# A change to a kernel

A Trainium2 kernel in raw Bass. Each change is traced through the code before it is run; then its result is given, and at the end why.

## The inputs

From the reference program:

~~~python
D_MODEL = 1024
BATCH = 1
SEQ = 256
DEPTH = 1
N_HEADS = 8
N_KV = 2
HEAD_DIM = 64
HPG = N_HEADS // N_KV
NSA_WIDTH = N_HEADS * HEAD_DIM
KV_WIDTH = N_KV * HEAD_DIM
ROPE_DIM = HEAD_DIM // 4
ROPE_THETA = 500000.0
CMP_BLOCK = 32
CMP_STRIDE = 16
SLC_BLOCK = 64
N_SLC = 16
WINDOW = 512
Q_BLOCK = 128
PHI_HIDDEN = 256
N_BRANCH = 3
LRU_WIDTH = D_MODEL
LRU_BLOCKS = 8
LRU_BD = LRU_WIDTH // LRU_BLOCKS
LRU_C = 8.0
CONV_W = 4
D_FF = 4 * D_MODEL
EPS = 1e-6
NEG = -1e30
FORCE_SCORE = 1e4
COL_WIDTHS = (NSA_WIDTH,) + (KV_WIDTH,) * 6 + (N_BRANCH * N_HEADS, LRU_WIDTH, LRU_WIDTH, 2 * D_MODEL)
IN_COLS = sum(COL_WIDTHS)
DEPTH_2 = 2
D_FF_2 = 2816
D_MIX = D_MODEL
N_KV_HEADS = 2
GROUP = N_HEADS // N_KV_HEADS
ATTN_W = N_HEADS * HEAD_DIM
KV_W = N_KV_HEADS * HEAD_DIM
CONV_CH = D_MIX - ATTN_W
CONV_WIDTH = 31
WINDOW_2 = 128
BLOCK = 128
ROT_DIM = HEAD_DIM // 4
PLE_DIM = 256
IN_W = ATTN_W + 2 * KV_W + 2 * CONV_CH
_drawn_inputs = setup_inputs
def setup_inputs(seed=0):
    out = dict(first_inputs(seed))
    for name, value in second_inputs(seed + 1).items():
        if name != "x":
            out[name + "_2"] = value
    return out
def setup_inputs(seed=0):
    import zlib
    import numpy as np
    out = dict(_drawn_inputs(seed))
    spreads = {}
    factors = {'norm1_w': 6.987,
     'q_norm_w': 8.0,
     'k_norm_w': 8.0,
     'phi_k_pos': 8.0,
     'phi_v_pos': 64.0,
     'conv_b': 3.979,
     'lru_ba': 22.187,
     'lru_bx': 8.0,
     'norm2_w': 3.159,
     'ffn1_norm_2': 8.0,
     'mix_norm_2': 3.561,
     'sinks_2': 44.008,
     'conv_ln_g_2': 37.936,
     'conv_ln_b_2': 43.544,
     'attn_out_norm_2': 46.048,
     'conv_out_norm_2': 48.432,
     'ffn2_norm_2': 8.0,
     'ple_norm_2': 59.728,
     'final_norm_2': 8.677,
     'conv_b_2': 8.0}
    for name, (base, spread) in spreads.items():
        noise = np.random.default_rng([zlib.crc32(name.encode()), seed]).standard_normal(out[name].shape)
        drawn = base * np.exp(spread * noise) if base else spread * noise
        out[name] = __import__('jax').numpy.asarray(drawn.astype(out[name].dtype))
    for name, factor in factors.items():
        out[name] = (out[name] * factor).astype(out[name].dtype)
    return out
~~~

## The kernel

This version passes the check below. Parts that the changes do not touch are left out, as marked.

~~~python
from contextlib import ExitStack
import numpy as np
import concourse.bass as bass
from concourse import mybir
F32 = mybir.dt.float32
F32R = mybir.dt.float32r
I32 = mybir.dt.int32
ALU = mybir.AluOpType
ACT = mybir.ActivationFunctionType
AX_X = mybir.AxisListType.X
P = 128
S = 256
TT = S // P
D = 1024
KD = D // P
# ... lines 16 to 18 left out
NEG = -1e30
HEADS, HD, KV = 8, 64, 2
PAIRS = HEADS // 2
ROT = HD // 4
HALF = ROT // 2
THETA = 500000.0
CMP_BLOCK, CMP_STRIDE = 32, 16
NCMP = (S - CMP_BLOCK) // CMP_STRIDE + 1
ROWS_C = KV * NCMP
KPHI = CMP_BLOCK * HD // P
PHI = 256
TAPS1 = 4
FF1 = 4096
KF1 = FF1 // P
OFF_KV, OFF_KW, OFF_XR, OFF_YR, OFF_GM = 512, 1024, 1304, 2328, 3352
W_KW = OFF_XR - OFF_KW
LAYERS = 2
FF2 = 2816
KF2 = FF2 // P
TAPS2 = 31
CONV = 512
KC = CONV // P
QUAD = P // KC
PHI_PART = P // QUAD
# ... lines 43 to 48 stand in the diff
KPLE = PLE // P
HALFW = COLS // 2
UPS = FF2 // HALFW
STAGE, SPLIT = 8, 4
SBUF_FIRST, LINE = 16512, 512
V1 = dict(norm1=0, norm2=8, conv_w=16, conv_b=48, ba=56, bx=64, lam=72, pos_k=80, pos_v=96)
NV1 = 112
V2 = dict(ffn1=0, mix=8, ffn2=16, attn=24, conv=28, conv_b=32, ln_g=36, ln_b=40)
NV2 = 44
STATS = dict(rstd=0, attn=TT, ple=2 * TT, e=4 * TT, half=5 * TT, q=7 * TT, conv=8 * TT, warm=9 * TT, last=11 * TT, ffn=14 * TT, norm=15 * TT)
C_STATS = 16 * TT
C_ID, C_EPS, C_M1, C_M2, C_ROPE, C_ROPEC, C_CMASK, C_ROWOK, C_INV, C_SEL, C_SELM, C_FOLD, C_END = np.cumsum(
    [0, P, 1, S, S, TT * 2 * ROT, 2 * ROT, TT * NCMP, TT, HALF, HEADS * NCMP, HEADS, QUAD]).tolist()
C_EARLY = C_M1
class Count:
    def __init__(self, const, terms=()):
        self.const, self.terms = const, [t for t in terms if t[0] is not None and t[1]]
    def __add__(self, n):
        return Count(self.const + n, self.terms)
    def slot(self, n):
        assert all(c % n == 0 for _, c in self.terms)
        return self.const % n
    def lap(self, n):
        assert all(c % n == 0 for _, c in self.terms)
        return Count(self.const // n, [(r, c // n) for r, c in self.terms])
    def value(self, times=1):
        v = self.const * times
        for r, c in self.terms:
            v = r * (c * times) + v
        return v
def wait(eng, sem, count, times=1):
    v = count.value(times)
    if not isinstance(v, int) or v > 0:
        eng.wait_ge(sem, v)
# ... lines 83 to 149 left out
    def link(self, ins):
        self.after(self.note(ins))
# ... lines 152 to 181 left out
def build(nc, a, consts, out, layers=LAYERS):
    ctx = ExitStack()
    with ctx:
# ... lines 185 to 201 left out
        taps2 = sb("taps2", [P, LAYERS, 2 * KC * TAP_PAIRS])
        taps_late = sb("taps_late", [P, LAYERS, LATE * KC])
# ... lines 204 to 215 left out
        x_hi = sb("x_hi", [P, KD, S], F32R)
        x_lo = sb("x_lo", [P, KD, S], F32R)
        h = sb("h", [P, TT, D])
        xs = sb("xs", [P, TT, D])
        rawt = xs[0:TAPS2 * KC, 1, 0:LAYERS * P].rearrange("p (l n) -> p l n", l=LAYERS)
        ang = xs[:, 0, 0:3 * TT * HALF].rearrange("p (i t f) -> p i t f", i=3, t=TT)
        x_rt, th, raw1, raw2, gate, x2, diag = overlay(
# ... lines 223 to 225 left out
            [("diag", [P, 2 * KC, PAIRS_PE, QUAD])])
# ... lines 227 to 272 left out
        y = sb("y", [P, KC, S], stack=mix2)
# ... lines 274 to 278 left out
        ysq = sm2[:, 0, :].rearrange("p (n s) -> p n s", n=KC)
# ... lines 280 to 295 left out
        u_t = sb("u_t", [P, 2 * KC, TAPS2 - 1 + S], stack=lay)
# ... lines 297 to 310 left out
        turns = ctx.enter_context(nc.psum_tensor("turns", [P, 2, 512], F32))
        turn = [turns[:, i, :] for i in range(2)]
# ... lines 313 to 388 left out
        s_in_place = sem("s_in_place")
        s_group_sum = sem("s_group_sum")
        s_norm_cols = sem("s_norm_cols")
        s_shifted = sem("s_shifted")
# ... lines 393 to 431 left out
        def evacuated(eng, name, layer=None):
            n = CHUNKS.at(name, 0, layer)
            wait(eng, acc_free[n.slot(2)], n.lap(2) + 1)
        def turn_read(eng, name, k, layer=None):
            n = TURNS.at(name, k, layer)
            wait(eng, turn_free[n.slot(2)], n.lap(2) + 1)
        def wide_sides(name, i, layer=None):
            d = CHUNKS.at(name, 0, layer).slot(2)
            return (acc[d], pair) if i % 2 == 0 else (acc[1 - d], turns)
        def wide_done(eng, name, i, layer=None, step=None):
# ... lines 442 to 446 left out
        def turns_read(eng, name, count, layer=None):
            for k in range(max(0, count - 2), count):
                turn_read(eng, name, k, layer)
        def shifted_pairs(half, blocks, bank):
            for c in blocks:
                for k in range(2):
                    for i in range(2):
                        quad, at = 2 * k + i, TAPS2 - 1 - i
                        yield (u_t[quad * QUAD:(quad + 1) * QUAD, half * KC + c, at:at + S],
                               bank[c * QUAD:(c + 1) * QUAD, k * S:(k + 1) * S])
# ... lines 457 to 591 left out
        def _(act):
            def split(name, layer=None, step=None, per_step=0, k=0, units=None):
                for i in units if units is not None else range(N_UNITS[name]):
                    n = UNITS.at(name, i + k, layer, step, per_step)
                    wait(act, landed[n.slot(STAGE)], n.lap(STAGE) + 1, 16)
                    if n.const >= SPLIT:
                        wait(act, unit_used, n + (1 - SPLIT))
                    t, w = tiles_of(name), width(name)
                    act.activation(w_hi[:, n.slot(SPLIT), 0:t, 0:w], stage[:, n.slot(STAGE), 0:t, 0:w],
                                   ACT.Copy).then_inc(hi_done, 1)
# ... lines 602 to 647 left out
            def turned_hi(dst, name, k, gain=None, layer=None, step=None, per_step=0, at=None):
                n = TURNS.at(name, k, layer, step, per_step)
                wait(act, turn_done, n + 1)
                bank = turn[n.slot(2)][:, :].rearrange("p (k s) -> p k s", k=2)
# ... lines 652 to 658 left out
            def turned_copy(dst, name, k, layer=None):
                n = TURNS.at(name, k, layer)
                wait(act, turn_done, n + 1)
                act.activation(dst, turn[n.slot(2)][:, :].rearrange("p (k s) -> p k s", k=2),
# ... lines 663 to 673 left out
            def joint_exps_t(name, m, s, probs, layer=None):
                for i in range(2):
                    n = TURNS.at(f"{name}{m}t", i, layer)
                    wait(act, turn_done, n + 1)
                    act.activation(probs[:, s, i * COLS:(i + 1) * COLS], turn[n.slot(2)][:, :],
# ... lines 679 to 695 left out
            for i in range(U):
                turned_hi(x_hi, "norm1", i, gain)
# ... lines 698 to 725 left out
            for k in range(2):
                n = TURNS.at("z", k)
                wait(act, turn_done, n + 1)
                bank = turn[n.slot(2)][:, :].rearrange("p (k s) -> p k s", k=2)
# ... lines 730 to 738 left out
            def lru_gate(which, k):
# ... lines 740 to 742 left out
                for m in range(2):
                    f = 2 * k + m
                    ins = act.activation(dst[:, f, :], turn[n.slot(2)][:, m * S:(m + 1) * S], ACT.Sigmoid,
# ... lines 746 to 810 left out
            act.activation(ghid_t[:, :, :],
                           turn[n.slot(2)][:, 0:4 * QUAD].rearrange("p (k s) -> p k s", k=4)[:, :, 0:ROWS_C],
# ... lines 813 to 850 left out
            act.activation(pc_t[:, :], turn[n.slot(2)][0:HEADS * NCMP, 0:S], ACT.Copy).then_inc(turn_free[n.slot(2)], 1)
# ... lines 852 to 889 left out
            for k in range(2):
                turned_hi(x_hi, "merged", k)
            split("nsa1")
            split("o0", units=range(3))
            for k in range(2, 4):
                turned_hi(x_hi, "merged", k)
# ... lines 896 to 938 left out
            def swiglu(f, after, layer, ahead=0):
# ... lines 940 to 953 left out
                act.activation(r_cols[:, :], turn[n.slot(2)][:, 0:S], ACT.Copy).then_inc(turn_free[n.slot(2)], 1)
# ... lines 955 to 976 left out
            def mix_boundary():
                rms_boundary("La_dn1", "Lmix", x_hi, vec2[:, layer, V2["mix"]:V2["mix"] + KD], "Lq", "La_dn", layer)
            def raw_boundary():
                split("Lb_dn1", layer, units=range(6))
                for k in (0, 1):
                    turned_hi(x_hi, "Lraw", k, None, layer)
                split("Lb_dn1", layer, units=range(6, N_UNITS["Lb_dn1"]))
                split("Lgate0", layer, units=range(3))
                for k in (2, 3):
                    turned_hi(x_hi, "Lraw", k, None, layer)
# ... lines 987 to 990 left out
            def embedding_squares(c):
                evacuated(act, f"Lple{c}", layer)
                for t in range(TT):
                    act.activation(hid2[:, t, :, :].rearrange("p t n -> p (t n)"), e_ple[:, t, c * COLS:(c + 1) * COLS],
                                   ACT.Square, scale=1.0 / D ** 0.5,
                                   accum_out=stat[:, STATS["ple"] + c * TT + t:STATS["ple"] + c * TT + t + 1]).then_inc(s_ple, 1)
            def warm(i):
                return stat[:, STATS["warm"] + i:STATS["warm"] + i + 1]
            for layer in range(layers):
# ... lines 1000 to 1024 left out
                split("Lca", layer, units=range(1, 2))
                joint_exps_t("Latt", 0, 0, pt2, layer)
                joint_exps("Latt", 1, 1, sm2, negm2, dsum2, layer, esink2)
                n = TURNS.at("Latt0v", 0, layer)
                wait(act, turn_done, n + 1)
                act.activation(mixt2[:, :, 0:P], turn[n.slot(2)][:, :].rearrange("p (n q) -> p n q", q=P),
                               ACT.Copy).then_inc(turn_free[n.slot(2)], 1)
                split("Lca", layer, units=range(2, 3))
                joint_exps_t("Latt", 1, 1, pt2, layer)
                joint_exps("Latt", 2, 0, sm2, negm2, dsum2, layer, esink2)
                n = TURNS.at("Latt1v", 0, layer)
                wait(act, turn_done, n + 1)
                act.activation(mixt2[:, 0:2, P:S], turn[n.slot(2)][:, 0:2 * P].rearrange("p (n q) -> p n q", q=P),
                               ACT.Copy).then_inc(turn_free[n.slot(2)], 1)
                split("Lca", layer, units=range(3, U))
                split("Lple0", layer)
                joint_exps_t("Latt", 2, 0, pt2, layer)
                b = chunk_done("Lcg", layer)
                rows_scaled(lambda t: sig[:, t, :], lambda t: acc[b][:, t, :], ACT.Sigmoid).then_inc(acc_free[b], 1)
                split("Lple1", layer)
                split("Lout_a0", layer, units=[0])
                act.wait_ge(s_zero, 3)
                for k in range(2):
                    if k == 1:
# ... lines 1049 to 1055 stand in the diff
                act.activation(att_sq, mixt2[:, :, :].rearrange("p n q -> p (n q)"), ACT.Square).then_inc(s_sqattn, 1)
                for k in range(2):
                    for p in (2 * k, 2 * k + 1):
                        at = V2["attn"] + p
                        ins = act.activation(x_hi[:, p, :], mixt2[:, p, :], ACT.Copy, scale=vec2[:, layer, at:at + 1])
                    ins.then_inc(s_mixhi, 1)
# ... lines 1062 to 1068 stand in the diff
                    act.activation(ysq[:, pair_of, :], y[:, pair_of, :], ACT.Square).then_inc(s_ysq, 1)
                rows = stat[:, STATS["attn"]:STATS["attn"] + TT]
# ... lines 1071 to 1076 stand in the diff
                wait(act, score_done, SCORES.at("Lsum", 2, layer))
                act.activation(stat[:, STATS["norm"]:STATS["norm"] + TT], score[:, 0:TT], ACT.Sqrt,
                               bias=eps).then_inc(score_free, 1)
                act.activation(warm(2), eps, ACT.Silu)
                split("Lout_c0", layer, units=[1])
                def silu_rows(n):
                    wait(act, s_yn, Count(n // 2 + 1, [(layer, 2)]))
                    act.activation(y[:, n, :], y[:, n, :], ACT.Silu, scale=vec2[:, layer, V2["ln_g"] + n:V2["ln_g"] + n + 1],
                                   bias=vec2[:, layer, V2["ln_b"] + n:V2["ln_b"] + n + 1]).then_inc(s_silu, 1)
                def rows_hi(n):
                    wait(act, s_silu, Count(n + 1, [(layer, KC)]))
# ... lines 1088 to 1095 stand in the diff
                rows_hi(2)
                group_squares(0, s_silu, Count(2, [(layer, KC)]))
                rows_hi(3)
                group_squares(1, s_silu, Count(4, [(layer, KC)]))
                split("Lout_c1", layer, units=[0])
                act.activation(warm(3), eps, ACT.Sqrt)
                wait(act, score_done, SCORES.at("Lsum", 4, layer))
                act.activation(stat[:, STATS["conv"]:STATS["conv"] + TT], score[:, 0:TT], ACT.Sqrt,
                               bias=eps).then_inc(score_free, 1)
                split("Lout_c1", layer, units=[1])
                embedding_squares(1)
                rms_boundary("Lout_c1", "Lb_norm", x2_hi, vec2[:, layer, V2["ffn2"]:V2["ffn2"] + KD], "Lb_up0", "Lout_c", layer, 2)
                root(stat[:, STATS["e"]:STATS["e"] + TT], "Lple", bias=eps, layer=layer)
                swiglu("b", raw_boundary, layer)
                split("Lgate1", layer, units=range(3))
                act.activation(warm(0), eps, ACT.Sigmoid)
                if layer + 1 == layers:
                    split("Lgate1", layer, units=[3])
                b = chunk_done("Lgate0", layer)
                act.activation(sig[:, :, :], acc[b][:, :, :], ACT.Sigmoid).then_inc(s_sigs, 1)
                if layer + 1 < layers:
                    split("Lgate1", layer, units=[3])
                if layer + 1 < layers:
                    split("La_up0", layer + 1, units=[0])
# ... lines 1120 to 1154 left out
        def _(dve):
            chain = Chain(dve, dve_chain)
            link, note, after = chain.link, chain.note, chain.after
            def split(name, layer=None, step=None, per_step=0, k=0, units=None):
                for i in units if units is not None else range(N_UNITS[name]):
                    n = UNITS.at(name, i + k, layer, step, per_step)
                    wait(dve, hi_done, n + 1)
                    t, w = tiles_of(name), width(name)
                    dve.tensor_tensor(w_lo[:, n.slot(SPLIT), 0:t, 0:w], stage[:, n.slot(STAGE), 0:t, 0:w],
                                      w_hi[:, n.slot(SPLIT), 0:t, 0:w].bitcast(F32), ALU.subtract).then_inc(lo_done, 1)
# ... lines 1165 to 1196 left out
            def turned_lo(hi, lo, name, k, gain=None, layer=None, step=None, per_step=0, at=None):
                n = TURNS.at(name, k, layer, step, per_step)
                wait(dve, turn_hi, HI_TURNS.at(name, k + 1, layer, step, per_step))
                bank = turn[n.slot(2)][:, :].rearrange("p (k s) -> p k s", k=2)
# ... lines 1201 to 1213 left out
            def add_residual(name, c, scale, layer=None):
# ... lines 1215 to 1224 left out
                dve.sem_inc(s_h, 1)
            def rotate(x, table, tmp, x1_x2, between=lambda i: None):
# ... lines 1227 to 1229 left out
                between(0)
# ... lines 1231 to 1233 left out
                between(1)
# ... lines 1235 to 1237 left out
            def rotate_heads(first, end, table, qk=qk, ropet=ropet, between=lambda i: None):
# ... lines 1239 to 1241 left out
                return rotate(x, part, [ropet[:, :, first:end, 0:HALF], ropet[:, :, first:end, HALF:ROT]],
                              (x[:, :, :, 0:HALF], x[:, :, :, HALF:ROT]), between)
            def joint_maxima(name, m, s, exps, mask, neg, layer=None, of_sink=None, halfway=lambda: None):
# ... lines 1245 to 1261 left out
                if of_sink is None:
                    dve.sem_inc(s_negm, 1)
# ... lines 1264 to 1287 left out
            def mixed_in(name, m, mixed, layer=None):
                n = TURNS.at(f"{name}{m}v", 0, layer)
                wait(dve, turn_done, n + 1)
                if m == 0:
                    dst, src = mixed[:, :, 0:P], turn[n.slot(2)][:, :].rearrange("p (n q) -> p n q", q=P)
                else:
                    dst = mixed[:, 2 * (m - 1):2 * m, P:S]
                    src = turn[n.slot(2)][:, 0:2 * P].rearrange("p (n q) -> p n q", q=P)
# ... lines 1296 to 1300 left out
            def vector_in(k, plan, done, free, bank, dst, cols):
# ... lines 1302 to 1304 left out
                dve.sem_inc(s_vec, 1)
# ... lines 1306 to 1315 left out
            for i in range(U):
                turned_lo(x_hi, x_lo, "norm1", i, gain)
# ... lines 1318 to 1391 left out
            def lru_out(k):
# ... lines 1393 to 1396 left out
                dve.tensor_tensor(xk, turn[n.slot(2)][:, :].rearrange("p (k s) -> p k s", k=2), xk,
# ... lines 1398 to 1443 left out
            rotate_heads(0, 12, ct[:, C_ROPE:C_ROPE + TT * 2 * ROT].rearrange("p (t r) -> p t r", t=TT),
                         between=beside_rotation).then_inc(s_qk, 1)
# ... lines 1446 to 1463 left out
            dve.tensor_copy(kvc[:, :, :], turn[n.slot(2)][0:ROWS_C, 0:2 * HD].rearrange("p (i d) -> p i d", i=2)).then_inc(
# ... lines 1465 to 1475 left out
            dve.tensor_tensor(vb[:, :, :], turn[n.slot(2)][0:HEADS * NCMP, 0:HD].unsqueeze(1).to_broadcast([HEADS * NCMP, HEADS, HD]),
# ... lines 1477 to 1489 left out
            def compressed_keys():
# ... lines 1491 to 1493 left out
                for i in range(2):
                    ins = dve.tensor_copy(kb[i * HD:(i + 1) * HD, :, i, :],
                                          turn[n.slot(2)][i * HD:(i + 1) * HD, 0:ROWS_C].rearrange("p (g n) -> p g n", g=KV))
# ... lines 1497 to 1503 left out
            bank = turn[n.slot(2)]
# ... lines 1505 to 1547 left out
            for k in range(2):
# ... lines 1549 to 1551 left out
                dve.tensor_tensor(dst, dst, turn[n.slot(2)][:, :].rearrange("p (n q) -> p n q", q=S),
# ... lines 1553 to 1581 left out
            dve.sem_inc(s_mixo, 1)
# ... lines 1583 to 1603 left out
            for k in range(2):
                turned_lo(x_hi, x_lo, "merged", k)
# ... lines 1606 to 1609 left out
            for k in range(2, 4):
                turned_lo(x_hi, x_lo, "merged", k)
# ... lines 1612 to 1654 left out
            taps_to = taps2[:, :, :].rearrange("p l (h c j) -> p l h c j", h=2, c=KC)
            for c in range(KC):
                for quad in range(KC):
# ... lines 1658 to 1661 left out
            dve.tensor_copy(taps_late[:, :, :], by_row[:, :, 2 * PAIRS_PE * KC:TAPS2 * KC]).then_inc(score_free, 1)
            link(dve.tensor_reduce(quad_ident, ident.rearrange("p (q m) -> p m q", q=KC), AX_X, ALU.add))
# ... lines 1664 to 1684 left out
            def swiglu(f, layer, between=lambda i: None, ahead=0):
# ... lines 1686 to 1727 left out
                dve.sem_inc(acc_free[CHUNKS.at(f"L{f}_up0", 0, layer).slot(2)], 1)
                after(half_r)
                for i in range(U, N_UNITS[f"L{f}_dn0"]):
# ... lines 1731 to 1733 left out
                    between(i)
# ... lines 1735 to 1743 left out
            dve.sem_inc(acc_free[b], 1)
            for layer in range(layers):
# ... lines 1746 to 1751 left out
                def diagonals(i):
                    if i == U:
                        wait(dve, unit_used, UNITS.at(f"La_up{UPS - 1}", U, layer))
                    if i in (U, U + 3):
                        for n in range(KC) if i == U else range(KC, 2 * KC):
# ... lines 1757 to 1763 left out
                rms_boundary(["La_dn0", "La_dn1"], "Lmix", x_hi, x_lo, vec2[:, layer, V2["mix"]:V2["mix"] + KD], "Lq", layer, "ffn")
# ... lines 1765 to 1780 left out
                dve.wait_ge(s_neg_sinks, layer + 1)
                joint_maxima("Latt", 0, 0, sm2, 1, negm2, layer, esink2)
                split("Lca", layer, units=range(1))
                joint_weights("Latt", 0, 0, sm2, dsum2, coef2, None, layer, esink2)
                split("Lca", layer, units=range(1, 2))
                joint_maxima("Latt", 1, 1, sm2, 1, negm2, layer, esink2)
                joint_weights("Latt", 1, 1, sm2, dsum2, coef2, None, layer, esink2)
                split("Lca", layer, units=range(2, 3))
                joint_maxima("Latt", 2, 0, sm2, 1, negm2, layer, esink2)
                joint_weights("Latt", 2, 0, sm2, dsum2, coef2, None, layer, esink2)
                split("Lca", layer, units=range(3, U))
                split("Lple0", layer)
                evacuated(dve, "Lcg", layer)
                for t in range(TT):
                    ins = dve.tensor_scalar(sig[:, t, :], sig[:, t, :], stat[:, t:t + 1], None, ALU.mult)
                link(ins)
                b = chunk_done("Lca", layer)
                dve.tensor_tensor(u[:, :, :], acc[b][:, :, :], sig[:, :, :], ALU.mult).then_inc(acc_free[b], 1)
                split("Lple1", layer)
                mixed_in("Latt", 2, mixt2, layer)
                for m in (1, 2):
                    turn_read(dve, f"Latt{m}v", 0, layer)
                dve.sem_inc(s_mixo, 1)
                dve.wait_ge(s_zero, 3)
# ... lines 1805 to 1815 stand in the diff
                        for k in range(2):
                            f = 2 * k + half
                            at = (LATE - 1 - back) * KC + f
                            w, rows = taps_late[:, layer, at:at + 1], bank[:, k * S:(k + 1) * S - back]
                            if back == 0:
                                bias = vec2[:, layer, V2["conv_b"] + f:V2["conv_b"] + f + 1]
                                ins = dve.tensor_scalar(y_late[:, f, :], rows, w, bias, ALU.mult, ALU.add)
                            else:
                                ins = dve.scalar_tensor_tensor(y_late[:, f, back:S], rows, w, y_late[:, f, back:S],
                                                               ALU.mult, ALU.add)
                        if back < LATE - 1:
                            link(ins)
                    ins.then_inc(s_late_taps, 1)
                    wait(dve, s_late_taps, Count(half + 1, [(layer, 2)]))
# ... lines 1830 to 1837 stand in the diff
                        at = V2["attn"] + p
                        ins = dve.scalar_tensor_tensor(x_lo[:, p, :], mixt2[:, p, :], vec2[:, layer, at:at + 1],
                                                       x_hi[:, p, :].bitcast(F32), ALU.mult, ALU.subtract)
                    ins.then_inc(s_mixlo, 1)
                split("Lout_a1", layer, units=range(1))
                wait(dve, s_conv, Count(1, [(layer, 1)]))
                for k in range(2):
                    of = slice(2 * k, 2 * k + 2)
                    dve.tensor_tensor(y[:, of, :], pair[:, k, :].rearrange("p (n s) -> p n s", s=S), y_late[:, of, :],
                                      ALU.add).then_inc(s_yin, 1)
                def sum_groups(src, half):
                    return note(dve.tensor_tensor(group_sums[:, half, :], src[:, 2 * half, :], src[:, 2 * half + 1, :],
                                                  ALU.add))
                def sum_halves(summed):
                    after(summed)
                    dve.tensor_tensor(all_sums, group_sums[:, 0, :], group_sums[:, 1, :], ALU.add).then_inc(s_group_sum, 1)
                wait(dve, s_yin, Count(2, [(layer, 2)]))
                summed = note(dve.tensor_tensor(group_sums[:, :, :], y[:, 0:2, :], y[:, 2:4, :], ALU.add))
                sum_halves(summed)
                split("Lout_a1", layer, units=range(1, 2))
                at = STATS["attn"]
                wait(dve, s_rattn, Count(1, [(layer, 1)]))
                dve.sem_inc(turn_free[TURNS.at("Lrows", 0, layer).slot(2)], 1)
                attn_factors = note(dve.reciprocal(stat[:, at:at + TT], stat[:, at:at + TT]))
# ... lines 1862 to 1868 left out
                dve.sem_inc(score_free, 1)
# ... lines 1870 to 1877 left out
                add_residual("Lout_a0", 0, stat[:, at:at + TT], layer)
# ... lines 1879 to 1884 left out
                dve.sem_inc(score_free, 1)
                for n in range(KC):
                    wait(dve, s_convhi, Count(n + 1, [(layer, KC)]))
                    dve.scalar_tensor_tensor(x_lo[:, 4 + n, :], y[:, n, :], vec2[:, layer, V2["conv"] + n:V2["conv"] + n + 1],
                                             x_hi[:, 4 + n, :].bitcast(F32), ALU.mult, ALU.subtract).then_inc(s_convlo, 1)
# ... lines 1890 to 1895 left out
                add_residual("Lout_a1", 1, stat[:, at:at + TT], layer)
# ... lines 1897 to 1922 left out
                for k in (0, 1):
                    turned_lo(x_hi, x_lo, "Lraw", k, None, layer)
# ... lines 1925 to 1928 left out
                for k in (2, 3):
                    turned_lo(x_hi, x_lo, "Lraw", k, None, layer)
# ... lines 1931 to 1947 left out
                dve.sem_inc(acc_free[CHUNKS.at("Lgate0", 0, layer).slot(2)], 1)
# ... lines 1949 to 1958 left out
                if layer + 1 < layers:
# ... lines 1960 to 1962 left out
                    dve.sem_inc(acc_free[CHUNKS.at("Lgate1", 0, layer).slot(2)], 1)
# ... lines 1964 to 1967 left out
            wait(dve, s_h, RESIDUAL.at("Lgate", 2, layers - 1))
            normed(slice(COLS, D), top).then_inc(s_normed, 1)
            dve.wait_ge(s_last, 2)
            dve.tensor_reduce(stat[:, 0:1], parts[:, 0:1, 0:2], AX_X, ALU.add).then_inc(s_row_sum, 1)
            left, right = slice(COLS, COLS + HALFW), slice(COLS + HALFW, D)
            gated_residual(left, 2, low)
            wait(dve, s_h, RESIDUAL.at("Lgate", 3, layers - 1))
            normed(left, low).then_inc(s_normed, 1)
            dve.wait_ge(s_last, 3)
            part = stat[:, at + 2 * TT + 1:at + 2 * TT + 2]
            dve.tensor_reduce(part, parts[:, 1:2, 0:2], AX_X, ALU.add).then_inc(s_row_sum, 1)
            gated_residual(right, 3, low)
            wait(dve, s_h, RESIDUAL.at("Lgate", 4, layers - 1))
            dve.wait_ge(s_row_sum, 2)
            dve.tensor_tensor_reduce(sm2[:, 1, right], h[:, 1, right], h[:, 1, right], scale=1.0 / D, scalar=part,
                                     op0=ALU.mult, op1=ALU.add, accum_out=stat[:, 1:2]).then_inc(s_row_sum, 1)
            dve.wait_ge(s_row_root, 1)
            dve.reciprocal(stat[:, 0:TT], stat[:, 0:TT]).then_inc(s_row_scale, 1)
            dve.wait_ge(s_row_scale, 1)
            dve.scalar_tensor_tensor(xs[:, 1, right], h[:, 1, right], stat[:, 1:2], gn[:, right], ALU.mult, ALU.mult)
            dve.wait_ge(s_normed, 3)
            dve.tensor_scalar(xs[:, 1, left], xs[:, 1, left], stat[:, 1:2], None, ALU.mult).then_inc(s_result[1], 1)
            dve.tensor_scalar(xs[:, 0, COLS:], xs[:, 0, COLS:], stat[:, 0:1], None, ALU.mult).then_inc(s_result[0], 1)
# ... lines 1991 to 1997 stand in the diff
                    wait(pe, acc_free[c.slot(2)], c.lap(2))
                last = N_UNITS[name] * tiles - 1
                for i in range(N_UNITS[name]) if units is None else units:
                    n = UNITS.at(name, i + k * N_UNITS[name], layer, step, 2 * N_UNITS[name])
                    for q in range(tiles):
                        kt = i * tiles + q
                        ready(kt)
                        if q == 0:
                            wait(pe, lo_done, n + 1)
                        wh, wl = w_hi[:, n.slot(SPLIT), q, 0:w], w_lo[:, n.slot(SPLIT), q, 0:w]
                        for t in range(TT if bank is None else 1):
                            if bank is None:
                                dst = acc[c.slot(2)][:, t, 0:w]
# ... lines 2011 to 2016 stand in the diff
                    mm.then_inc(unit_used, 1)
            def turned(name, k, pieces, layer=None, step=None, per_step=0):
                n = TURNS.at(name, k, layer, step, per_step)
                if n.const >= 2:
                    wait(pe, turn_free[n.slot(2)], n.lap(2))
                at = 0
                for src in pieces:
                    rows_in, cols_in = src.shape
                    mm = pe.transpose(turn[n.slot(2)][0:cols_in, at:at + rows_in], src, ident[0:rows_in, 0:rows_in])
                    at += rows_in
                mm.then_inc(turn_done, 1)
            def pieces(src, k):
                return [src[:, t, f * P:(f + 1) * P] for f in (2 * k, 2 * k + 1) for t in range(TT)]
            def turn_rows(name, src, count, layer=None):
                for k in range(count):
                    turned(name, k, pieces(src, k), layer)
            def free(plan, sem_free, name, k, layer=None):
                wait(pe, sem_free, plan.at(name, k, layer))
            def joint_scores(name, m, q, keys, kbase, layer=None):
                t, (heads_in, w) = min(m, 1), joint_heads(m)
                per = heads_in // 2
                free(SCORES, score_free, name, m, layer)
                for k in range(per):
# ... lines 2040 to 2049 left out
            def joint_values(name, m, s, probs, v, layer=None):
# ... lines 2051 to 2053 left out
                for x in range(2):
                    g = x if m == 0 else m - 1
                    for i in range(2):
# ... lines 2057 to 2059 left out
                        mm = pe.matmul(turn[n.slot(2)][i * HD:(i + 1) * HD, at:at + 2 * P], v(0 if m == 0 else x, g), src,
# ... lines 2061 to 2075 left out
            def first_unit(i):
# ... lines 2077 to 2081 left out
                for q in range(UNIT_K):
# ... lines 2083 to 2086 left out
                    for t in range(TT):
                        product(q, t, x_hi, w_hi, start=i == 0 and q == 0)
                    if q == 0:
                        turn_read(pe, "norm1", i)
                    for t in range(TT):
                        product(q, t, x_lo, w_hi)
# ... lines 2093 to 2095 left out
                for q in range(UNIT_K):
# ... lines 2097 to 2100 left out
                    for t in range(TT):
                        mm = product(q, t, x_hi, w_lo, stop=i + 1 == U and q + 1 == UNIT_K)
# ... lines 2103 to 2110 left out
            chunk("q", x_hi, x_lo, ready=vectors_in)
# ... lines 2112 to 2115 left out
            chunk("kw", x_hi, x_lo)
            chunk("xr0", x_hi, x_lo)
# ... lines 2118 to 2124 left out
            def fill(name, units):
                chunk(name, x_hi, x_lo, units=units)
            def next_turn(name, k=0, layer=None):
                n = TURNS.at(name, k, layer)
                wait(pe, turn_free[n.slot(2)], n.lap(2))
                return turn[n.slot(2)]
# ... lines 2131 to 2170 left out
            pe.sem_inc(score_done, 1)
# ... lines 2172 to 2280 left out
            chunk("lru0", lru_hi, lru_lo, ready=attention_in)
            pe.wait_ge(s_nsalo, 2)
            chunk("nsa0", nsa_hi, nsa_lo)
            chunk("lru1", lru_hi, lru_lo, ready=merged_first)
            chunk("nsa1", nsa_hi, nsa_lo)
            def first_half(name, residual, last, layer=None):
                def ready(kt):
# ... lines 2288 to 2291 left out
                return ready
            def second_half(name, residual, layer=None, count=2):
                def ready(kt):
# ... lines 2295 to 2300 left out
                return ready
            chunk("o0", x_hi, x_lo, ready=merged_second)
            chunk("o1", x_hi, x_lo, ready=first_half("norm2", "o", "o1"))
            def wide_chunk(name, i, hidden, chunk_slot, others_free, layer=None, step=None, ready=lambda kt: None,
# ... lines 2305 to 2314 left out
                for first in range(0, U, 2):
# ... lines 2316 to 2318 left out
                    for unit, n in both:
                        for q, m in products:
                            kt = unit * UNIT_K + q
                            if m == 0 and i == 0:
                                ready(kt)
# ... lines 2324 to 2336 left out
            def ff_chunk(i, step=None, ready=lambda kt: None):
# ... lines 2338 to 2342 left out
                wide_chunk("f0", i, "ff", "d0", others_free, None, step, ready)
            ff_chunk(0, ready=second_half("norm2", "o"))
# ... lines 2345 to 2348 left out
            def last_ff(kt):
                if kt == 0:
                    wait(pe, s_hid_lo, HIDDEN.at("ff", NF - 1))
                elif kt == 5 * UNIT_K:
                    rows_t = TAPS2 * KC
# ... lines 2354 to 2361 left out
            chunk("d0", f_hi, f_lo, ready=last_ff)
# ... lines 2363 to 2369 left out
            def norm_rest(residual, layer):
                def ready(kt):
# ... lines 2372 to 2377 left out
                return ready
            chunk("d1", f_hi, f_lo, ready=lambda kt: norm_first(kt, 20, RESIDUAL.at("d", 1), 0))
            def swiglu(f, layer, first=lambda kt: None, last=lambda kt: None):
# ... lines 2381 to 2389 left out
                def up_chunk(i, step=None, ready=lambda kt: None, order=range(4)):
                    wide_chunk(f"L{f}_up0", i, f"L{f}_hid", f"L{f}_up0", others_free, layer, step, ready, order)
                factors_in = TURNS.at(f"L{f}_r", 0, layer).slot(2)
                up_chunk(0, ready=first)
# ... lines 2394 to 2402 left out
                        wait(pe, s_hid_lo, HIDDEN.at(f"L{f}_hid", UPS - 2, layer))
                    elif kt == KF2 - 2 * HALFW // P:
                        wait(pe, s_hid_lo, HIDDEN.at(f"L{f}_hid", UPS - 1, layer))
                    elif kt == KF2 - HALFW // P:
                        wait(pe, s_hid_lo, HIDDEN.at(f"L{f}_hid", UPS, layer))
                wait(pe, wide_free, HIDDEN.at(f"L{f}_hid", UPS - 1, layer))
                chunk(f"L{f}_dn0", g_hi, g_lo, layer, ready=last_hid)
                chunk(f"L{f}_dn1", g_hi, g_lo, layer, ready=last)
            for layer in range(layers):
                swiglu("a", layer, norm_rest(RESIDUAL.at("La_dn", 0, layer), layer),
                       first_half("Lmix", "La_dn", "La_dn1", layer))
                mix_rest = second_half("Lmix", "La_dn", layer)
                def embedding_in(kt):
                    mix_rest(kt)
                    if kt == KD - UNIT_K:
                        wait(pe, s_pcur, Count(1, [(layer, 1)]), 16)
                        turned("Lp", 0, pieces(pcur, 0), layer)
                chunk("Lq", x_hi, x_lo, layer, ready=embedding_in)
                def conv_round(half, weights, src, first, last):
                    for c in range(KC):
                        for k in range(2):
                            rows_in, n = slice(2 * k * QUAD, 2 * (k + 1) * QUAD), half * KC + c
                            mm = pe.matmul(pair[c * QUAD:(c + 1) * QUAD, k, half * S:(half + 1) * S], weights(rows_in, n),
                                           src(rows_in, n), start=first, stop=last)
# ... lines 2427 to 2432 stand in the diff
                                            lambda rows_in, n: u_t[rows_in, n, 2 * j:2 * j + S], j == 0, j == PAIRS_PE - 1)
                    mm.then_inc(s_conv, 1)
                def values_of_layer(s, g):
                    return vv2[:, s, g * HD:(g + 1) * HD]
                def beside_gate(kt):
                    if kt == 1:
                        wait(pe, s_kd, Count(2, [(layer, 1)]))
                        turned("Lk", 0, pieces(kd2[:, :, :, :, :].rearrange("p t b i d -> p t (b i d)"), 0), layer)
                    elif kt == 2:
                        turn_read(pe, "Lk", 0, layer)
                        turns_read(pe, "Lq", 2, layer)
                        joint_scores("Latt", 0, qt2, kt2, 0, layer)
                    elif kt == 7:
                        joint_scores("Latt", 1, qt2, kt2, 0, layer)
                        joint_turns("Latt", 0, 0, sm2, layer)
                def beside_conv_in(kt):
                    if kt == 0:
                        joint_values("Latt", 0, 0, pt2, values_of_layer, layer)
                    elif kt == 1:
                        joint_scores("Latt", 2, qt2, kt2, 0, layer)
                    elif kt == 2:
                        joint_turns("Latt", 1, 1, sm2, layer)
                    elif kt == 3:
# ... lines 2456 to 2458 left out
                chunk("Lkv", x_hi, x_lo, layer)
                wait(pe, s_qk, Count(2, [(layer, 2)]))
                turn_rows("Lq", qk2[:, :, 0:HEADS, :].rearrange("p t n d -> p t (n d)"), 2, layer)
                chunk("Lcg", x_hi, x_lo, layer, ready=beside_gate)
                chunk("Lca", x_hi, x_lo, layer, ready=beside_conv_in)
# ... lines 2464 to 2468 left out
                chunk("Lple0", pl_hi, pl_lo, layer, ready=lambda kt: conv_in_turn(0) if kt == 1 else None)
                conv_in_turn(1)
                chunk("Lple1", pl_hi, pl_lo, layer)
# ... lines 2472 to 2478 left out
                def row_factors_spread(kt):
                    if kt == 0:
                        free(SCORES, score_free, "Lsum", 1, layer)
                        wait(pe, s_group_sum, Count(2, [(layer, 3)]))
                        for t in range(TT):
                            mm = pe.matmul(score[:, t:t + 1], all_sums[:, t * P:(t + 1) * P], mean[:, 0:1],
                                           start=True, stop=True)
                        mm.then_inc(score_done, 1)
                    elif kt == 1:
                        wait(pe, s_norm_cols, Count(1, [(layer, 1)]))
                        for t in range(TT):
                            column = stat[:, STATS["norm"] + t:STATS["norm"] + t + 1]
                            mm = pe.matmul(score[:, t * P:(t + 1) * P], column.to_broadcast([P, P]), ident,
                                           start=True, stop=True)
                        mm.then_inc(score_done, 1)
                pe.wait_ge(s_zero, 3)
                wait(pe, s_mixlo, Count(2, [(layer, 2)]))
                def squares_mean(kt):
                    if kt == 0:
                        wait(pe, s_att_sums, Count(2, [(layer, 2)]))
                        bank = next_turn("Lrows", 0, layer)
                        for t in range(TT):
                            mm = pe.matmul(bank[:, t:t + 1], att_sums[:, 2 * S + t * P:2 * S + (t + 1) * P], mean[:, 0:1],
                                           start=True, stop=True)
                        mm.then_inc(turn_done, 1)
# ... lines 2504 to 2510 stand in the diff
                        wait(pe, s_group_sum, Count(3, [(layer, 3)]))
                        free(SCORES, score_free, "Lsum", 3, layer)
                        for t in range(TT):
                            mm = pe.matmul(score[:, t:t + 1], all_sums[:, t * P:(t + 1) * P], mean[:, 0:1],
                                           start=True, stop=True)
                        mm.then_inc(score_done, 1)
                chunk("Lout_c0", x_hi[:, 4:, :], x_lo[:, 4:, :], layer, ready=row_means)
                chunk("Lout_c1", x_hi[:, 4:, :], x_lo[:, 4:, :], layer, ready=first_half("Lb_norm", "Lout_c", "Lout_c1", layer))
                swiglu("b", layer, second_half("Lb_norm", "Lout_c", layer),
                       first_half("Lraw", "Lb_dn", "Lb_dn1", layer))
                chunk("Lgate0", x_hi, x_lo, layer, ready=second_half("Lraw", "Lb_dn", layer))
                if layer + 1 < layers:
                    chunk("Lgate1", x_hi, x_lo, layer, ready=lambda kt: norm_first(
                        kt, KD // 2, RESIDUAL.at("Lgate", 1, layer), layer + 1))
            c = CHUNKS.at("Lgate1", 0, layers - 1)
            wait(pe, acc_free[c.slot(2)], c.lap(2))
            def last_rows(bank, t, cols):
                for kt in range(KD):
                    n = UNITS.at("Lgate1", kt // UNIT_K, layers - 1)
                    wait(pe, lo_done, n + 1)
                    wh, wl = (w[:, n.slot(SPLIT), kt % UNIT_K, cols] for w in (w_hi, w_lo))
                    xh, xl = (x[:, kt, t * P:(t + 1) * P] for x in (x_hi, x_lo))
                    pe.matmul(bank, xh, wh, start=kt == 0, stop=False)
# ... lines 2534 to 2555 left out
~~~

## The check

Each version is built for the chip and then run in the instruction-level simulator with its race detector on. The run must end, and the outputs must be finite and agree with the reference within bounds. A version can fail by a data race, a semaphore race, a deadlock, NaN or inf, wrong values, a read of memory that it has not written, or a refusal by the build. The simulator fills memory that was never written with NaN and refuses most reads of bytes that still belong to an earlier tile. The race detector takes semaphore waits and drains, with what follows from them, as order. Queue order serves between TensorE's matmuls and transposes, except in the row-tile case below; on another engine it does not order a compute instruction's write after an earlier compute instruction's read, whatever the distance. It also counts as data races, when nothing orders them, two engines on one PSUM bank and 32-partition quadrant, reads included; two matmuls from different row tiles of one tiling mode into one bank and quadrant; and two Pool instructions in which different Q7 cores both read or both write the same 16 partitions, the cores being counted from each operand's start partition. A wait on an engine's compute instruction covers its earlier compute instructions. Most reads of SBUF or PSUM bytes last written under another tensor's name are refused, padding included.

## Change 1, to the kernel above

~~~diff
--- before.py
+++ after.py
@@ -43,6 +43,7 @@
 PHI_ROUNDS = 2 * KPHI // PHI_PART
 TAP_PAIRS = (TAPS2 + 1) // 2
 PAIRS_PE = 14
+ACT_BLOCKS = (2, 3)
 LATE = TAPS2 - 2 * PAIRS_PE
 WINDOW = 128
 PLE = 256
@@ -1049,7 +1050,7 @@
                         split("Lout_a0", layer, units=[1])
                     n = TURNS.at("Lu", k, layer)
                     wait(act, turn_done, n + 1)
-                    for copy_to, copy_from in shifted_pairs(k, range(KC // 2), turn[n.slot(2)]):
+                    for copy_to, copy_from in shifted_pairs(k, range(ACT_BLOCKS[k]), turn[n.slot(2)]):
                         ins = act.activation(copy_to, copy_from, ACT.Copy)
                     ins.then_inc(s_shifted, 1)
                 wait(act, s_mixo, Count(2, [(layer, 1)]))
@@ -1062,7 +1063,6 @@
                 for c in range(2):
                     embedding_out(c)
                 split("Lout_a1", layer)
-                embedding_squares(0)
                 def group_squares(half, ready, count):
                     wait(act, ready, count)
                     pair_of = slice(2 * half, 2 * half + 2)
@@ -1071,6 +1071,7 @@
                 n = TURNS.at("Lrows", 0, layer)
                 wait(act, turn_done, n + 1)
                 act.activation(rows, turn[n.slot(2)][:, 0:TT], ACT.Sqrt, bias=eps).then_inc(s_rattn, 1)
+                embedding_squares(0)
                 split("Lout_c0", layer, units=[0])
                 for half in range(2):
                     group_squares(half, s_centred, Count(half + 1, [(layer, 2)]))
@@ -1088,8 +1089,8 @@
                     act.activation(x_hi[:, 4 + n, :], y[:, n, :], ACT.Copy,
                                    scale=vec2[:, layer, V2["conv"] + n:V2["conv"] + n + 1]).then_inc(s_convhi, 1)
                 silu_rows(0)
+                rows_hi(0)
                 silu_rows(1)
-                rows_hi(0)
                 rows_hi(1)
                 silu_rows(2)
                 silu_rows(3)
@@ -1805,11 +1806,9 @@
                 def shifted_half(k):
                     n = TURNS.at("Lu", k, layer)
                     wait(dve, turn_done, n + 1)
-                    for copy_to, copy_from in shifted_pairs(k, range(KC // 2, KC), turn[n.slot(2)]):
+                    for copy_to, copy_from in shifted_pairs(k, range(ACT_BLOCKS[k], KC), turn[n.slot(2)]):
                         ins = dve.tensor_copy(copy_to, copy_from)
-                    link(ins)
-                    wait(dve, s_shifted, Count(k + 1, [(layer, 2)]))
-                    dve.sem_inc(s_in_place, 1)
+                    ins.then_inc(s_in_place, 1)
                 def late_taps(half):
                     bank = turn[TURNS.at("Lu", half, layer).slot(2)]
                     for back in range(LATE):
@@ -1830,8 +1829,12 @@
                     dve.sem_inc(turn_free[TURNS.at("Lu", half, layer).slot(2)], 1)
                 for half in range(2):
                     shifted_half(half)
+                    if half == 1:
+                        split("Lout_a0", layer, units=[0])
+                    wait(dve, s_shifted, Count(half + 1, [(layer, 2)]))
+                    wait(dve, s_in_place, Count(half + 1, [(layer, 2)]))
                     late_taps(half)
-                split("Lout_a0", layer)
+                split("Lout_a0", layer, units=[1])
                 for k in range(2):
                     wait(dve, s_mixhi, Count(k + 1, [(layer, 2)]))
                     for p in (2 * k, 2 * k + 1):
@@ -1991,7 +1994,7 @@
         @block.tensor
         def _(pe):
             def chunk(name, hi, lo, layer=None, step=None, k=0, ready=lambda kt: None, bank=None,
-                      units=None):
+                      units=None, between=lambda kt: None):
                 c = CHUNKS.at(name, k, layer, step, 2) if bank is None else None
                 w, tiles = width(name), tiles_of(name)
                 if bank is None and c.const >= 2 and (units is None or 0 in units):
@@ -2011,6 +2014,8 @@
                                 xh, xl = hi[:, kt, t * P:(t + 1) * P], lo[:, kt, t * P:(t + 1) * P]
                             else:
                                 dst, xh, xl = bank, hi[:, kt, :], lo[:, kt, :]
+                            if t:
+                                between(kt)
                             pe.matmul(dst, xh, wh, start=kt == 0, stop=False)
                             pe.matmul(dst, xh, wl, start=False, stop=False)
                             mm = pe.matmul(dst, xl, wh, start=False, stop=kt == last)
@@ -2427,6 +2432,7 @@
                     return mm
                 def conv():
                     for half in range(2):
+                        wait(pe, s_shifted, Count(half + 1, [(layer, 2)]))
                         wait(pe, s_in_place, Count(half + 1, [(layer, 2)]))
                         for j in range(PAIRS_PE):
                             mm = conv_round(half, lambda rows_in, n: diag[rows_in, n, j, :],
@@ -2504,7 +2510,7 @@
                     elif kt == 2:
                         feature_means()
                 chunk("Lout_a0", x_hi, x_lo, layer, ready=squares_mean)
-                chunk("Lout_a1", x_hi, x_lo, layer, ready=row_factors_spread)
+                chunk("Lout_a1", x_hi, x_lo, layer, between=row_factors_spread)
                 def row_means(kt):
                     wait(pe, s_convlo, Count(kt + 1, [(layer, KC)]))
                     if kt == 3:
~~~

### Trace

1. The hunks, in order.
 - `ACT_BLOCKS = (2, 3)` is a new module constant.
 - ScalarE's Lu copies cover `range(ACT_BLOCKS[k])` (PSUM `turn` bank into `u_t`, then `s_shifted`).
 - `embedding_squares(0)` moves from before `group_squares` to after the Lrows root (`hid2`, `stat`, `s_ple`).
 - `rows_hi(0)` moves ahead of `silu_rows(1)` (`x_hi[:,4,:]`, `s_convhi`).
 - VectorE copies `range(ACT_BLOCKS[k], KC)`. Its `link` and `s_shifted` wait go, and `s_in_place` rides on the last copy.
 - VectorE splits Lout_a0 unit 0 inside half 1, waits on `s_shifted` and `s_in_place`, runs `late_taps`, and splits unit 1 afterwards.
 - `chunk` gains `between`, called when t is nonzero.
 - `conv` also waits on `s_shifted`.
 - Lout_a1 passes `row_factors_spread` as `between` instead of `ready`.

2. Coverage of the blocks. KC = 4. At k = 0 ScalarE takes c = 0,1 and VectorE c = 2,3. At k = 1 ScalarE takes c = 0,1,2 and VectorE c = 3. Each c writes `u_t[quad rows, half*KC + c, at:at+S]` with at = 30 or 29, so n = 0..3 and then 4..7 are each written once. Both VectorE ranges are non-empty, so `ins` is bound.

3. Do the two engines meet in one PSUM quadrant? The source is `bank[c*QUAD:(c+1)*QUAD, ...]`, so c is the quadrant. Half 0 gives {0,1} against {2,3}; half 1 gives {0,1,2} against {3}. The Trainium skill's PSUM page says different quadrants of one bank run clean. `late_taps(half)` reads all 128 partitions of the bank, but `wait(dve, s_shifted, Count(half + 1, [(layer, 2)]))` stands in front of it: 1 and 2 in layer 0, 3 and 4 in layer 1. While ScalarE copies Lu 1, VectorE may be in `late_taps(0)` on the other `turn` bank. No collision remains.

4. ScalarE is the new writer of n = 6. Can it overtake the previous layer's conv read of `u_t`, or the zero fill whose column 29 it overwrites? ScalarE has passed `act.wait_ge(s_zero, 3)` and then `wait(act, turn_done, n + 1)` for Lu. That TensorE increment comes after the previous layer's conv, and a wait on an engine's compute instruction covers its earlier compute instructions. Closed for n = 6 just as for n = 4 and 5.

5. `s_in_place` formerly implied `s_shifted`. `conv` now waits for both: in layer 0, half 0 on 1 and 1, half 1 on 2 and 2. The ScalarE blocks are covered by `s_shifted`, and the VectorE blocks by `ins.then_inc(s_in_place, 1)` on the last copy. The diagonals written earlier by VectorE are covered by that completion too. There are still two increments per layer from one engine in order, matching `(layer, 2)`. No other printed line waits on `s_in_place`, apart from VectorE's own wait before `late_taps`.

6. With `link(ins)` gone, does VectorE lose an order it needed? `late_taps` reads PSUM and writes `y_late`, while the copies write `u_t`. VectorE also waits on `s_in_place` itself before `late_taps`, so the completion order is kept. The bank is released with `dve.sem_inc(turn_free...)` after `s_late_taps`, which also lies behind the `s_shifted` wait. ScalarE's reads are therefore done before the next transpose into that bank.

7. Does the moved Lout_a0 split block? VectorE's unit 0 waits for ScalarE's `hi_done`, and ScalarE does `split("Lout_a0", layer, units=[0])` before any Lu copy. ScalarE's unit 0 needs the unit four earlier (Lple0 unit 0), and unit 1 needs Lple0 unit 1. Neither depends on the later VectorE steps. ScalarE's unit 1 is issued at k == 1 ahead of its copy, as before. `lo_done` still rises in the order unit 0, unit 1, so TensorE's `n + 1` counts hold. `w_lo` reuse is ordered through `hi_done`, itself behind `unit_used`.

8. `embedding_squares(0)` now follows `wait(act, turn_done, n + 1)` for Lrows. Can Lrows need `s_ple`? TensorE issues Lrows at kt == 0 of Lout_a0 after `s_att_sums`. The producer of `s_att_sums` is left out; the printed chain starts from `s_sqattn`, incremented well before. The acc_free value that `evacuated` waits for is already supplied by the evacuation of Lple0, and a later increment only raises it. `hid2` is scratch that `embedding_squares(1)` still uses later, so its span brackets the new position. The `stat` columns are 4..5, beside the attention columns 2..3. `s_rattn` now simply fires sooner.

9. `rows_hi(0)` waits for `s_silu` = 4*layer + 1, which `silu_rows(0)` just ahead supplies, so ScalarE cannot stall itself. `rows_hi(1)` waits for +2 after `silu_rows(1)`. The `s_convhi` order stays 0,1,2,3, matching VectorE's loop. `silu_rows(1)` writes `y[:,1,:]` while VectorE may read `y[:,0,:]`; these are disjoint.

10. `between` in `chunk`: TT = 2, so it fires once per kt, at t = 1, after the three t = 0 matmuls. Lout_a1 has bank None. At kt = 0 the open groups are acc t = 0 and, next, t = 1; `between` writes `score`, a separate tensor from `acc`. No `first_mm` clears an open group. The helper's `mm` is its own local, so `mm.then_inc(unit_used, 1)` still belongs to the last chunk matmul.

11. Could the later position deadlock? TensorE now waits for `lo_done` of Lout_a1 unit 0 before reaching `s_group_sum` 2. VectorE does `split("Lout_a1", layer, units=range(1))` before `s_conv` and before any `sum_halves`. ScalarE does `split("Lout_a1", layer)` before the Lrows root; its units need Lple0 and Lple1 used, both already issued on TensorE. kt = 0 and kt = 1 are both in unit 0, so unit 1 is not needed for `s_norm_cols`. For `s_group_sum` 2 the squares on ScalarE follow `split("Lout_c0", units=[0])`, which needs Lout_a0 unit 0 used, already issued. Unit 1 of Lout_c0 comes after the Sqrt for `Lsum` 2, whose matmuls lie at kt = 0 of Lout_a1; it needs only Lout_a0 unit 1. No cycle.

12. Weighing: every wait dropped by the split of `s_in_place` reappears at its two printed consumers. The riskiest new access is ScalarE's read of quadrant 2 of the second Lu bank beside VectorE; it is closed by the quadrant split and by `wait(dve, s_shifted, ...)` before `late_taps`. The remaining doubt is left-out waiters on `s_in_place` or `s_ple`. The forecast is a pass.

Verdict before the run: it passes the check (chance of passing: 90 in 100).

### Result

The version passed the check. It also gave the right result on a Trainium2 chip.

## Why change 1 passed

A near version failed with a data race:

~~~text
PsumBankConflict: PSUM bank conflict (core 0): DVE READ(turns) and the earlier Activation READ(turns) both use PSUM bank 4, partitions 0-31, and nothing orders them: the earlier instruction is Activation instruction #535 and engine DVE is only synchronized with Activation instructions through #530.
Prior Instruction I-2123 : ACT Activation out=[dt.float32@u_t_set+219677:[[2288, 32], [1, 256]]] in=[dt.float32@turns_set+256:[[1024, 32], [1, 256]], 0, 1, 0] func=ActivationFunctionType.Copy 
[cut]
~~~

From that version to this one:

~~~diff
--- before.py
+++ after.py
@@ -1827,11 +1827,13 @@
                     ins.then_inc(s_late_taps, 1)
                     wait(dve, s_late_taps, Count(half + 1, [(layer, 2)]))
-                    wait(dve, s_shifted, Count(half + 1, [(layer, 2)]))
-                    wait(dve, s_in_place, Count(half + 1, [(layer, 2)]))
                     dve.sem_inc(turn_free[TURNS.at("Lu", half, layer).slot(2)], 1)
                 for half in range(2):
                     shifted_half(half)
+                    if half == 1:
+                        split("Lout_a0", layer, units=[0])
+                    wait(dve, s_shifted, Count(half + 1, [(layer, 2)]))
+                    wait(dve, s_in_place, Count(half + 1, [(layer, 2)]))
                     late_taps(half)
-                split("Lout_a0", layer)
+                split("Lout_a0", layer, units=[1])
                 for k in range(2):
                     wait(dve, s_mixhi, Count(k + 1, [(layer, 2)]))
~~~

The place most likely to break is the Lu bank in PSUM. ScalarE copies from quadrants 0 and 1 in half 0 and from 0, 1 and 2 in half 1, while VectorE copies the rest. Different quadrants of one bank may be accessed together, as the PSUM skill page says. `late_taps` is different: it reads `bank[:, ...]`, all 128 partitions. What keeps that right is `wait(dve, s_shifted, Count(half + 1, [(layer, 2)]))` standing before `late_taps(half)`.

The near version waits only at the end of `late_taps`, before the `turn_free` increment. That guards reuse of the bank, but not VectorE's own reads. Its message names a ScalarE copy into `u_t` offset 219677 = 96*2288 + 29, which is quadrant 3, block 0, column 29: a half 0 copy reading partitions 0-31. The VectorE read is not named; it is likely in `late_taps(0)`, whose reads are the ones that reach that quadrant. Both are reads, and the skill page counts read against read as a collision.

The rule comes from the message and that page. In the kernel before the change, the `s_shifted` wait inside `shifted_half` gave the protection. `conv` regains the dropped implication by its own `s_shifted` wait.

The trace in hindsight. The forecast was right, and step 3 decided it: it set `late_taps` reading all partitions against the `s_shifted` wait in front, the very wait the near version had put too late. The recounted values hold: blocks 0,1 then 0,1,2; columns 29 and 30; `s_silu` 4*layer + 1; `stat` 4..5 beside 2..3. Steps 7 and 11 count units on an unprinted `UNIT_K` and unit order. Step 8 leans on the left-out producer of `s_att_sums` and on an evacuation of Lple0 that is not printed. The pass settles, for the simulator, the doubt over unseen waiters on `s_in_place` and `s_ple`; the chip run gave the right result too.

To carry over. When two engines split a PSUM bank by quadrant and one then reads the whole bank, check that its wait for the other engine's reads stands before that read, not merely before the bank is released.
